# A change to a kernel

A Trainium2 kernel in Tile. Each change is traced through the code before it is run; then its result is given, and at the end why.

## The inputs

From the reference program:

~~~python
D_MODEL = 2048
BATCH = 1
SEQ = 256
DEPTH = 1
HEAD_DIM = 128
N_ATTN_HEADS = 8
ATTN_W = N_ATTN_HEADS * HEAD_DIM
DILATED_PATTERNS = ((128, 1), (512, 4), (2048, 16))
BAND_BLOCK = 128
N_GLA_HEADS = 4
GLA_DK = 128
GLA_DV = 256
GLA_KW = N_GLA_HEADS * GLA_DK
GLA_VW = N_GLA_HEADS * GLA_DV
GLA_GATE_RANK = 16
GLA_TAU = 16.0
GLA_CHUNK = 64
MIX_COLS = 3 * ATTN_W + 2 * GLA_KW + 2 * GLA_VW + GLA_GATE_RANK
N_MEM = 256
N_XATTN_HEADS = 4
XATTN_W = N_XATTN_HEADS * HEAD_DIM
D_FF = 5632
ROPE_THETA = 10000.0
EPS = 1e-6
NEG = -1e30
kernel_name = "hybrid_dilated_gla_macaron_layer"
_drawn_inputs = setup_inputs
def setup_inputs(seed: int = 0) -> dict:
    key = jax.random.key(seed)
    ks = iter(jax.random.split(key, 32))
    L = DEPTH
    def w(shape, fan_in):
        return jax.random.normal(next(ks), shape, jnp.float32) * (fan_in ** -0.5)
    def gain(shape):
        return 1.0 + 0.02 * jax.random.normal(next(ks), shape, jnp.float32)
    return {
        "x": jax.random.normal(next(ks), (BATCH, SEQ, D_MODEL), jnp.float32),
        "mem": jax.random.normal(next(ks), (BATCH, N_MEM, D_MODEL), jnp.float32),
        "ffn1_norm": gain((L, D_MODEL)),
        "ffn1_w_gate": w((L, D_MODEL, D_FF), D_MODEL),
        "ffn1_w_up": w((L, D_MODEL, D_FF), D_MODEL),
        "ffn1_w_down": w((L, D_FF, D_MODEL), D_FF),
        "mix_norm": gain((L, D_MODEL)),
        "w_in": w((L, D_MODEL, MIX_COLS), D_MODEL),
        "attn_q_norm": gain((L, HEAD_DIM)),
        "attn_k_norm": gain((L, HEAD_DIM)),
        "gla_w_gate2": w((L, GLA_GATE_RANK, GLA_KW), GLA_GATE_RANK),
        "gla_b_gate2": 0.01 * jax.random.normal(next(ks), (L, GLA_KW), jnp.float32),
        "gla_out_norm": gain((L, GLA_DV)),
        "w_out": w((L, ATTN_W + GLA_VW, D_MODEL), ATTN_W + GLA_VW),
        "xattn_norm": gain((L, D_MODEL)),
        "mem_norm": gain((L, D_MODEL)),
        "xattn_w_q": w((L, D_MODEL, XATTN_W), D_MODEL),
        "xattn_w_k": w((L, D_MODEL, XATTN_W), D_MODEL),
        "xattn_w_v": w((L, D_MODEL, XATTN_W), D_MODEL),
        "xattn_q_norm": gain((L, HEAD_DIM)),
        "xattn_k_norm": gain((L, HEAD_DIM)),
        "xattn_w_o": w((L, XATTN_W, D_MODEL), XATTN_W),
        "ffn2_norm": gain((L, D_MODEL)),
        "ffn2_w_gate": w((L, D_MODEL, D_FF), D_MODEL),
        "ffn2_w_up": w((L, D_MODEL, D_FF), D_MODEL),
        "ffn2_w_down": w((L, D_FF, D_MODEL), D_FF),
    }
def setup_inputs(seed=0):
    import zlib
    import numpy as np
    out = dict(_drawn_inputs(seed))
    spreads = {}
    factors = {'ffn1_norm': 5.372,
     'mix_norm': 3.38,
     'attn_q_norm': 8.0,
     'attn_k_norm': 8.0,
     'gla_b_gate2': 8.0,
     'gla_out_norm': 7.755,
     'xattn_norm': 8.0,
     'mem_norm': 8.0,
     'xattn_q_norm': 8.0,
     'xattn_k_norm': 8.0,
     'ffn2_norm': 7.815}
    for name, (base, spread) in spreads.items():
        noise = np.random.default_rng([zlib.crc32(name.encode()), seed]).standard_normal(out[name].shape)
        drawn = base * np.exp(spread * noise) if base else spread * noise
        out[name] = __import__('jax').numpy.asarray(drawn.astype(out[name].dtype))
    for name, factor in factors.items():
        out[name] = (out[name] * factor).astype(out[name].dtype)
    return out
~~~

## The kernel

This version passes the check below. Parts that the changes do not touch are left out, as marked.

~~~python
from contextlib import ExitStack
import concourse.bass as bass
import concourse.tile as tile
from concourse import mybir
from concourse.masks import make_identity
from concourse._compat import with_exitstack
F32 = mybir.dt.float32
F32R = mybir.dt.float32r
U32 = mybir.dt.uint32
AF = mybir.ActivationFunctionType
ALU = mybir.AluOpType
AX = mybir.AxisListType
PSUM = bass.MemoryType.PSUM
P = 128
S = 256
TT = S // P
D = 2048
NC = D // 512
FF = 5632
NF = FF // 512
EPS = 1e-6
NEG = 1e30
HD = 128
CH = 64
WPRI = 200
WARM = 10
PR0 = 10
PR1 = 9
ATT = 4
XK = 7
MEML = 3
SCD = 1
SCI = 1
ROPE = 8
XPRI = 170
MEM0 = 2
MEMS = 3
UB = 36
SB = 6
FRAW = 3
FWB = 3
PARTS = ((0, 1, 2, 3), (4, 5, 6, 7), (8, 9, 10))
@with_exitstack
def layer_kernel(ctx: ExitStack, tc: tile.TileContext, A: dict, out: bass.AP):
    nc = tc.nc
    V, SC, G, PE, SY = nc.vector, nc.scalar, nc.gpsimd, nc.tensor, nc.sync
    con = ctx.enter_context(tc.tile_pool(name="con", bufs=1))
    wp = ctx.enter_context(tc.tile_pool(name="wp", bufs=3))
    ws = ctx.enter_context(tc.tile_pool(name="ws", bufs=FWB))
    sp = ctx.enter_context(tc.tile_pool(name="sp", bufs=SB))
    st = ctx.enter_context(tc.tile_pool(name="st", bufs=16))
    pa = ctx.enter_context(tc.tile_pool(name="pa", bufs=4, space=PSUM))
    pm = ctx.enter_context(tc.tile_pool(name="pm", bufs=4, space=PSUM))
    phase = {}
    def open_phase(name, half_step):
        phase.update(half_step=half_step, loads=0,
                     pool=tc.alloc_tile_pool(name=name, bufs=1, reuse_waits="tile"))
    def close_phase():
        phase["pool"].release()
    def U(shape, dt, name):
        return phase["pool"].tile(shape, dt, tag="u", name=name, bufs=UB)
    def FT(tag, bufs, shape, dt, name):
        return phase["pool"].tile(shape, dt, tag=tag, name=name, bufs=bufs)
    def W2(shape, name, dt=F32):
        return sp.tile(shape, dt, tag="w", name=name)
    def ST(n, name):
        return st.tile([P, n], F32, tag="st", name=name)
    def PM(shape, name):
        return pm.tile(shape, F32, tag="ps", name=name)
    pend = []
    def later(n, fn):
        pend.append([n, fn])
    def tick():
        due = []
        for e in pend:
            e[0] -= 1
            if e[0] <= 0:
                due.append(e)
        for e in due:
            pend.remove(e)
            e[1]()
    gain = con.tile([P, 82], F32, name="gain")
    xload, wload = [], []
    open_phase("half1", True)
    with tc.high_priority(100000):
        SY.dma_start(gain, A["gains"])
        for g in range(3):
            raw = wp.tile([P, 4, 512], F32, tag="raw", name="raw")
            wload.append(raw)
            step = 2 if g else 1
            xr = FT("h", 8, [P, 4, S], F32, "xr")
            xload.append(xr)
            for k in range(0, 4, step):
                SY.dma_start(xr[:, k:k + step], A["xT"][g, :, k:k + step])
                SY.dma_start(raw[:, k:k + step], A["ffn1_w_gate"][0, g, :, k:k + step])
    xs = [con.tile([P, TT, 512], F32, name=f"x{c}") for c in range(NC)]
    def load(W, c, g):
        if wload:
            return wload.pop(0)
        kn, n = W.shape[-2:]
        with tc.high_priority(WPRI):
            phase["loads"] += 1
            if phase["half_step"] and phase["loads"] % 2:
                raw = FT("raw", FRAW, [P, kn, n], F32, "raw")
            else:
                raw = wp.tile([P, kn, n], F32, tag="raw", name="raw")
            SY.dma_start(raw, W[c, g])
        return raw
    def split(wh, wl, src):
        SC.copy(wh, src)
        V.tensor_sub(wl, src, wh.bitcast(F32))
    def split_tiles(kn, n):
        return tuple(ws.tile([P, kn, n], F32R, tag=x, name=x) for x in ("wh", "wl"))
    def wgroup(W, c, g, fine=None):
        raw = load(W, c, g)
        n = W.shape[-1]
        kn = W.shape[-2]
        with tc.high_priority(WPRI):
            wh, wl = split_tiles(kn, n)
            for i in range(kn if fine else 1):
                d = slice(i, i + 1) if fine else slice(0, kn)
                if fine:
                    fine(i)
                split(wh[:, d], wl[:, d], raw[:, d])
        ks = [(kn * g + kk, wh[:, kk], wl[:, kk]) for kk in range(kn)]
        yield ks[:kn // 2]
        yield ks[kn // 2:]
    def mm3(acc, lhs, half, first, last, ts=range(TT), seeded=False):
        for t in ts:
            for i, (k, wh, wl) in enumerate(half):
                lh, ll = lhs(k, t)
                PE.matmul(acc[t], lh, wh, start=first and i == 0, stop=False, skip_group_check=seeded)
                PE.matmul(acc[t], lh, wl, start=False, stop=False, skip_group_check=seeded)
                PE.matmul(acc[t], ll, wh, start=False, stop=last and i == len(half) - 1, skip_group_check=seeded)
    def sums_of(ga, gb, put):
        (ah, al), (bh, bl) = ga, gb
        fa, fb = (FT("h", 8, [P, 4, S], F32, n) for n in ("fa", "fb"))
        V.tensor_add(fa, ah.bitcast(F32), al.bitcast(F32))
        V.tensor_add(fb, bh.bitcast(F32), bl.bitcast(F32))
        t0, t1 = slice(0, P), slice(P, S)
        sa, sb = (FT("h", 8, [P, 2, 4, P], F32, n) for n in ("sa", "sb"))
        V.tensor_sub(sa[:, 0], fa[:, :, t1], fb[:, :, t1])
        V.tensor_sub(sa[:, 1], sa[:, 0], fa[:, :, t0])
        V.tensor_sub(sb[:, 0], fa[:, :, t0], fa[:, :, t1])
        V.tensor_add(sb[:, 1], fb[:, :, t0], sa[:, 1])
        for i, x in enumerate((sa, sb)):
            split(*put(i), x)
    def product(acc, lhs, w, start):
        wh, wl = w
        first = start
        for i, j, w in ((0, 0, wh), (1, 0, wh), (0, 1, wl)):
            for k in range(4):
                PE.matmul(acc, lhs(k)[i], w[:, k], start=first, stop=j == 1 and k == 3, skip_group_check=not start)
                first = False
        tick()
    def strassen(Wl, cl, Wr, cr, lhs, ab, sums, groups):
        a, b = ab
        ral, rar = load(Wl, cl, a), load(Wr, cr, a)
        rbr, rbl = load(Wr, cr, b), load(Wl, cl, b)
        def parts(src):
            with tc.high_priority(WPRI):
                wh, wl = split_tiles(4, 512)
                split(wh, wl, src)
            return wh, wl
        def add(dst, x, y):
            with tc.high_priority(WPRI):
                V.tensor_add(dst, x, y)
        def accumulate(dst, x):
            with tc.high_priority(WPRI):
                G.dma_start(dst, x, accum_op=ALU.add)
        def of(g, t):
            return lambda k: lhs(4 * g + k, t)
        def s_(i):
            return lambda k: tuple(x[:, i, k] for x in sums)
        x, y = PM([P, 512], "x"), PM([P, 512], "y")
        c0l, c0r, c1r = (pa.tile([P, 512], F32, tag="acc", name="acc") for _ in range(3))
        product(x, of(a, 0), parts(ral), True)
        with tc.high_priority(WPRI):
            SC.copy(c0l, x)
        add(ral, ral, rar)
        accumulate(rar, rbr)
        product(y, s_(0), parts(ral), True)
        with tc.high_priority(WPRI):
            ys = W2([P, 512], "ys")
            SC.copy(ys, y)
        add(ral, ral, rbr)
        product(x, s_(1), parts(ral), False)
        with tc.high_priority(WPRI):
            V.tensor_sub(c0r, ys, x)
        product(c0l, of(b, 0), parts(rbl), False)
        accumulate(ral, rbl)
        product(x, s_(2), parts(rar), False)
        with tc.high_priority(WPRI):
            V.tensor_sub(c1r, ys, x)
        product(c0r, s_(3), parts(rbr), False)
        accs = ((c0l, x), (c0r, c1r))
        for i, g in enumerate(groups):
            for acc, W, c in zip(accs, (Wl, Wr), (cl, cr)):
                for h, half in enumerate(wgroup(W, c, g)):
                    mm3(acc, lhs, half, False, i == len(groups) - 1 and h == 1, seeded=True)
                    tick()
                if i == 0 and W is Wl and c == cl:
                    product(x, of(b, 1), parts(ral), False)
        return accs
    def proj(W, c, lhs, groups, fine=None, last=False):
        n = W.shape[-1]
        acc = [pa.tile([P, n], F32, tag="acc", name="acc") for _ in range(TT)]
        groups = list(groups)
        for i, g in enumerate(groups):
            if fine and i:
                fine(4 * i)
            if last and i == len(groups) - 1:
                both = [w for half in wgroup(W, c, g) for w in half]
                for t in range(TT):
                    mm3(acc, lhs, both, i == 0, True, (t,))
                break
            for h, half in enumerate(wgroup(W, c, g, fine if i == 0 else None)):
                mm3(acc, lhs, half, i == 0 and h == 0, i == len(groups) - 1 and h == 1)
                tick()
        return acc
    def split_from_psum(hi, lo, ps):
        SC.copy(hi, ps)
        V.tensor_sub(lo, ps, hi.bitcast(F32))
    xT = {}
    def xtiles(c):
        hi = con.tile([P, 4, S], F32R, name=f"xTh{c}", tag=f"xTh{c}")
        lo = con.tile([P, 4, S], F32R, name=f"xTl{c}", tag=f"xTl{c}")
        xT[c] = (hi, lo)
        return hi, lo
    def packed_load(src, k0, n):
        xr = U([P, n, S], F32, "xr")
        SY.dma_start(xr, src[k0 // 4, :, k0 % 4:k0 % 4 + n])
        return xr
    def packed(xr, k0, n, hi, lo, g0):
        if n == 1:
            SC.activation(xr[:, 0], xr[:, 0], AF.Copy, scale=gain[:, g0 + k0:g0 + k0 + 1])
        else:
            G.tensor_tensor(xr, xr, gain[:, g0 + k0:g0 + k0 + n].unsqueeze(2).broadcast_to([P, n, S]), op=ALU.mult)
        SC.copy(hi, xr)
        V.tensor_sub(lo, xr, hi.bitcast(F32))
    def sumsq(c, src, ss):
        for t in range(TT):
            junk = W2([P, 512], "junk")
            SC.activation(junk, src[:, t], AF.Square, accum_out=ss[:, t, c:c + 1])
    def norm_chunk(c, src, g0, ss):
        sumsq(c, src, ss)
        def turn():
            hi, lo = xtiles(c)
            for t in range(TT):
                tp = PM([P, 4, P], "tp")
                for j in range(4):
                    PE.transpose(tp[:, j], src[:, t, j * P:(j + 1) * P], ident)
                xg = W2([P, 4, P], "xg")
                V.tensor_tensor(xg, tp, gain[:, g0 + 4 * c:g0 + 4 * c + 4].unsqueeze(2).broadcast_to([P, 4, P]),
                                op=ALU.mult)
                sl = slice(t * P, (t + 1) * P)
                SC.copy(hi[:, :, sl], xg)
                V.tensor_sub(lo[:, :, sl], xg, hi[:, :, sl].bitcast(F32))
        later(1, turn)
    def lhs_x(k, t):
        hi, lo = xT[k // 4]
        sl = slice(t * P, (t + 1) * P)
        return hi[:, k % 4, sl], lo[:, k % 4, sl]
    def rpow(dst, src):
        G.tensor_tensor(dst, src, mhalf[:, :src.shape[1]], op=ALU.pow)
    def rstd_of(ss, name):
        tot = ST(TT, name + "t")
        V.tensor_reduce(tot, ss, axis=AX.X, op=ALU.add)
        ms = ST(TT, name + "m")
        V.tensor_scalar(ms, tot, 1.0 / D, EPS, op0=ALU.mult, op1=ALU.add)
        r = con.tile([P, TT], F32, name=name)
        rpow(r, ms)
        return r
    def new_ss(name):
        return con.tile([P, TT, NC], F32, name=name)
    def ffn(pre, r, after, fine=None, last=False):
        wg, wu, wd = (A[f"{pre}_w_{n}"] for n in ("gate", "up", "down"))
        hT = {}
        def turn(f, hs):
            hi, lo = (FT("h", 8, [P, 4, S], F32R, n) for n in ("hTh", "hTl"))
            for t in range(TT):
                tp = PM([P, 4, P], "tp")
                for j in range(4):
                    PE.transpose(tp[:, j], hs[t][:, j * P:(j + 1) * P], ident)
                sl = slice(t * P, (t + 1) * P)
                split_from_psum(hi[:, :, sl], lo[:, :, sl], tp)
            hT[f] = (hi, lo)
        def lhs_h(k, t):
            sl = slice(t * P, (t + 1) * P)
            return tuple(p[:, k % 4, sl] for p in hT[k // 4])
        sums = None
        for part in PARTS:
            for f in part:
                if sums is None:
                    gate = proj(wg, f, lhs_x, range(4), fine)
                    if callable(r):
                        r = r()
                else:
                    gate, upv = strassen(wg, f, wu, f, lhs_x, (0, 1), sums, (2, 3))
                sg = []
                with tc.high_priority(WPRI):
                    for t in range(TT):
                        s = W2([P, 512], "sg")
                        SC.activation(s, gate[t], AF.Silu, scale=r[:, t:t + 1])
                        sg.append(s)
                if sums is None:
                    sums = tuple(FT(n, 1, [P, 4, 4, P], F32R, n) for n in ("sh", "sl"))
                    sums_of(xT[0], xT[1], lambda i: tuple(p[:, 2 * i:2 * i + 2] for p in sums))
                    upv = proj(wu, f, lhs_x, range(4))
                hs = []
                with tc.high_priority(WPRI):
                    for t in range(TT):
                        h = W2([P, 512], "h")
                        V.scalar_tensor_tensor(h, upv[t], r[:, t:t + 1], sg[t], op0=ALU.mult, op1=ALU.mult)
                        hs.append(h)
                later(2, lambda f=f, hs=hs: turn(f, hs))
            end = part is PARTS[-1]
            for c in range(NC):
                acc = proj(wd, c, lhs_h, part, last=last and end and c == NC - 1)
                for t in range(TT):
                    V.scalar_tensor_tensor(xs[c][:, t], acc[t], 0.5, xs[c][:, t], op0=ALU.mult, op1=ALU.add)
                if end:
                    after(c)
    def head_scale(acc, r, r2, t, scale_in, sign, name):
        sq = W2([P, 4, HD], "sq")
        SC.activation(sq, acc.rearrange("p (h d) -> p h d", d=HD), AF.Square)
        ss = ST(4, name + "s")
        V.tensor_reduce(ss, sq, axis=AX.X, op=ALU.add)
        ms = ST(4, name + "m")
        a, b = (1.0, HD * EPS) if scale_in else (1.0 / HD, EPS)
        V.tensor_scalar(ms, ss, r2[:, t:t + 1], None, op0=ALU.mult)
        V.tensor_scalar(ms, ms, a, b, op0=ALU.mult, op1=ALU.add)
        rs = ST(4, name + "r")
        rpow(rs, ms)
        f = ST(4, name + "f")
        V.tensor_scalar(f, rs, r[:, t:t + 1], sign, op0=ALU.mult, op1=ALU.mult)
        return f
    def squared(r, name):
        r2 = con.tile([P, TT], F32, name=name)
        V.tensor_mul(r2, r, r)
        return r2
    mhalf = con.tile([P, P], F32, name="mhalf")
# ... lines 343 to 347 left out
        PE.matmul(wps, mhalf, mhalf, start=True, stop=True)
    ident = con.tile([P, P], F32, name="ident")
    make_identity(nc, ident)
    def first(k):
        if k < 4:
            if k == 0:
# ... lines 354 to 358 left out
        else:
            with tc.high_priority(WPRI):
# ... lines 361 to 363 left out
                else:
                    xr = FT("h", 8, [P, 4, S], F32, "xr")
                    SY.dma_start(xr, A["xT"][k // 4])
                for j in (0, 2):
                    packed(xr[:, j:j + 2], k + j, 2, hi[:, j:j + 2], lo[:, j:j + 2], 0)
    def load_x():
        ss1 = new_ss("ss1")
        for c in range(NC):
            with tc.high_priority(XPRI - 34 * c):
                SY.dma_start(xs[c], A["x"][0, :, c * 512:(c + 1) * 512].rearrange("(t p) d -> p t d", p=P))
            sumsq(c, xs[c], ss1)
        return rstd_of(ss1, "r1")
    ss2 = new_ss("ss2")
    ffn("ffn1", load_x, lambda c: norm_chunk(c, xs[c], 16, ss2), fine=first)
    r2 = rstd_of(ss2, "r2")
    close_phase()
    open_phase("middle", False)
    win = A["w_in"]
    r2sq = squared(r2, "r2sq")
    rq = con.tile([P, TT], F32, name="rq")
    V.tensor_scalar(rq, r2, float(HD) ** -0.5, None, op0=ALU.mult)
    graw = U([P, 16, 16], F32, "graw")
    SY.dma_start(graw, A["w_rank"])
    ghl = U([P, 16, 32], F32R, "ghl")
    SC.copy(ghl[:, :, 0:16], graw)
    V.tensor_sub(ghl[:, :, 16:32], graw, ghl[:, :, 0:16].bitcast(F32))
    wg2 = U([33, 512], F32, "wg2")
    SY.dma_start(wg2, A["w_rank2"])
    glrT = U([33, S], F32, "glrT")
    G.memset(glrT[32:33, :], 1.0)
    keep = U([P, P], F32, "keep")
    G.memset(keep, 1.0)
    G.memset(keep.rearrange("p (c j) -> p c j", j=CH)[:, :, 0:1], 0.0)
    hm = con.tile([P, 2], F32, name="hm")
    G.memset(hm, 0.0)
    G.memset(hm[0:CH, 0:1], 1.0)
    G.memset(hm[CH:P, 1:2], 1.0)
    cm = U([P, P], U32, "cm")
    SY.dma_start(cm, A["c_chunk"])
    gon = U([P, 256], F32, "gon")
    SY.dma_start(gon, A["gla_out_norm"][0].partition_broadcast(P))
    cnt = U([P, 384], F32, "cnt")
    SY.dma_start(cnt, A["c_count"])
    off = U([P, 384], F32, "off")
    SY.dma_start(off, A["c_mask"])
    def per_t(name):
        return [U([P, 4, P], F32, name) for _ in range(TT)]
    eb, enb, edec = per_t("eb"), per_t("enb"), per_t("edec")
    qeT, keT, kdT = per_t("qeT"), per_t("keT"), per_t("kdT")
    def gated(which, c):
        acc = proj(win, c, lhs_x, range(4))
        sc_ = []
        for t in range(TT):
            qs = U([P, 512], F32, "qs")
            SC.activation(qs, acc[t], AF.Copy, scale=(rq if which == "q" else r2)[:, t:t + 1])
            sc_.append(qs)
        def turn():
            for t in range(TT):
                tp = PM([P, 4, P], "tp")
                for j in range(4):
                    PE.transpose(tp[:, j], sc_[t][:, j * P:(j + 1) * P], ident)
                if which == "q":
                    V.tensor_mul(qeT[t], tp, eb[t])
                else:
                    V.tensor_mul(keT[t], tp, enb[t])
                    V.tensor_mul(kdT[t], tp, edec[t])
        return turn
    q_turn = gated("q", 6)
    r2b = con.tile([P, TT, 32], F32, name="r2b")
    V.tensor_copy(r2b, r2.unsqueeze(2).broadcast_to([P, TT, 32]))
    gps = PM([32, S], "gps")
    for k in range(16):
        hi, lo = xT[k // 4]
        PE.matmul(gps, ghl[:, k], hi[:, k % 4], start=(k == 0), stop=False)
        PE.matmul(gps, ghl[:, k], lo[:, k % 4], start=False, stop=(k == 15))
    rps = PM([32, S], "rps")
    for t in range(TT):
        PE.matmul(rps[:, t * P:(t + 1) * P], r2b[:, t], ident, start=True, stop=True)
    rrow = W2([32, S], "rrow")
    SC.copy(rrow, rps)
    V.tensor_mul(glrT[0:32, :], gps, rrow)
    def decays():
        zps, lzs = [], []
        for t in range(TT):
            zp = PM([P, 4, P], "zp")
            for h in range(4):
                PE.matmul(zp[:, h], wg2[:, h * P:(h + 1) * P], glrT[:, t * P:(t + 1) * P], start=True, stop=True)
            zps.append(zp)
        for t in range(TT):
            lz = U([P, 4, P], F32, "lz")
            SC.activation(lz, zps[t], AF.Abs)
            lzs.append(lz)
        for t in range(TT):
            SC.activation(lzs[t], lzs[t], AF.Exp, scale=-1.0)
        for t in range(TT):
            SC.activation(lzs[t], lzs[t], AF.Ln, bias=1.0)
        for t in range(TT):
            la = U([P, 4, P], F32, "la")
            V.scalar_tensor_tensor(la, zps[t], 0.0, lzs[t], op0=ALU.min, op1=ALU.subtract)
            cb = U([P, 4, P], F32, "cb")
            for h in range(4):
                V.tensor_tensor_scan(cb[:, h], keep, la[:, h], 0.0, op0=ALU.mult, op1=ALU.add)
            cb4 = cb.rearrange("p h (c j) -> p (h c) j", j=CH)
            bd = U([P, 8, CH], F32, "bd")
            V.tensor_tensor(bd, cb4[:, :, CH - 1:CH].broadcast_to([P, 8, CH]), cb4, op=ALU.subtract)
            SC.activation(eb[t], cb, AF.Exp, scale=1.0 / 16.0)
            SC.activation(enb[t], cb, AF.Exp, scale=-1.0 / 16.0)
            SC.activation(edec[t].rearrange("p h (c j) -> p (h c) j", j=CH), bd, AF.Exp, scale=1.0 / 16.0)
    later(1, decays)
    later(7, q_turn)
    k_turn = gated("k", 7)
    kd = []
    def kd_turn():
        for t in range(TT):
            tp = PM([P, 4, P], "tp")
            for j in range(4):
                PE.transpose(tp[:, j], kdT[t][:, j], ident)
            for c in range(2 if t == 0 else 1):
                k_ = U([P, 4, P], F32, "kd")
                SC.activation(k_, tp, AF.Copy, scale=hm[:, c:c + 1])
                kd.append(k_)
    at = per_t("at")
    for t in range(TT):
        G.memset(at[t], 0.0)
    def gated_scores():
        for t in range(TT):
            ap = PM([P, 4, P], "ap")
            for h in range(4):
                PE.matmul(ap[:, h], keT[t][:, h], qeT[t][:, h], start=True, stop=True)
            V.copy_predicated(at[t], cm.unsqueeze(1).broadcast_to([P, 4, P]), ap)
    later(1, k_turn)
    later(3, gated_scores)
    later(4, kd_turn)
    vg = [[U([P, 512], F32, "vg") for _ in range(TT)] for _ in range(2)]
    og = [[U([P, 512], F32, "og") for _ in range(TT)] for _ in range(2)]
    sts = {}
    orr = {}
    def states(p2):
        for c in range(3):
            t, j = c // 2, c % 2
            dsp = PM([P, 2, 256], "dsp")
            for hh in range(2):
                PE.matmul(dsp[:, hh], kd[c][:, 2 * p2 + hh], vg[p2][t][:, hh * 256:hh * 256 + 256], start=True, stop=True)
            sh = U([P, 2, 256], F32, "sh")
            if c == 0:
                SC.copy(sh, dsp)
            else:
                for hh in range(2):
                    V.scalar_tensor_tensor(sh[:, hh], sts[p2, c - 1][:, hh],
                                           eb[t][:, 2 * p2 + hh, j * CH + CH - 1:j * CH + CH], dsp[:, hh],
                                           op0=ALU.mult, op1=ALU.add)
            sts[p2, c] = sh
    def outputs(p2):
        oss = ST(4, "oss")
        for t in range(TT):
            op = PM([P, 2, 256], "op")
            for hh in range(2):
                h = 2 * p2 + hh
                PE.matmul(op[:, hh], at[t][:, h], vg[p2][t][:, hh * 256:hh * 256 + 256], start=True, stop=True)
                for c in (2 * t, 2 * t + 1):
                    if c:
                        rows = slice((c % 2) * CH, (c % 2) * CH + CH)
                        PE.matmul(op[rows, hh], qeT[t][:, h, rows], sts[p2, c - 1][:, hh], start=False,
                                  stop=False, skip_group_check=True)
            SC.copy(og[p2][t], op.rearrange("p a b -> p (a b)"))
            for hh in range(2):
                junk = W2([P, 256], "junk")
                SC.activation(junk, og[p2][t][:, hh * 256:hh * 256 + 256], AF.Square,
                              accum_out=oss[:, 2 * t + hh:2 * t + hh + 1])
        om = ST(4, "om")
        V.tensor_scalar(om, oss, 1.0 / 256, EPS, op0=ALU.mult, op1=ALU.add)
        rr = con.tile([P, 4], F32, name=f"orr{p2}")
        rpow(rr, om)
        orr[p2] = rr
    for p2 in range(2):
        acc = proj(win, 8 + p2, lhs_x, range(4))
        for t in range(TT):
            SC.activation(vg[p2][t], acc[t], AF.Copy, scale=r2[:, t:t + 1])
        later(1, lambda p2=p2: states(p2))
        later(3, lambda p2=p2: outputs(p2))
    mT = {}
    def gate_turn(p2, o2s):
        for t in range(TT):
            hi = U([P, 4, P], F32R, "mTh")
            lo = U([P, 4, P], F32R, "mTl")
            tp = PM([P, 4, P], "tp")
            for j in range(4):
                PE.transpose(tp[:, j], o2s[t][:, j * P:(j + 1) * P], ident)
            split_from_psum(hi, lo, tp)
            mT[2 + p2, t] = (hi, lo)
    for p2 in range(2):
        acc = proj(win, 10 + p2, lhs_x, range(4))
        o2s = []
        for t in range(TT):
            sr = W2([P, 2, 256], "sr")
            SC.activation(sr, acc[t].rearrange("p (a b) -> p a b", b=256), AF.Silu, scale=r2[:, t:t + 1])
            gs_ = W2([P, 2, 256], "gsr")
            G.tensor_tensor(gs_, sr, gon.unsqueeze(1).broadcast_to([P, 2, 256]), op=ALU.mult)
            o2 = U([P, 512], F32, "o2")
            for hh in range(2):
                vs = slice(hh * 256, hh * 256 + 256)
                V.scalar_tensor_tensor(o2[:, vs], og[p2][t][:, vs], orr[p2][:, 2 * t + hh:2 * t + hh + 1], gs_[:, hh],
                                       op0=ALU.mult, op1=ALU.mult)
            o2s.append(o2)
        later(2, lambda p2=p2, o2s=o2s: gate_turn(p2, o2s))
    gb = W2([P, 4, HD], "gb")
    SY.dma_start(gb.rearrange("p a d -> p (a d)"), A["rope_gains"].partition_broadcast(P))
    tab = per_t("tab")
    for t in range(TT):
        SY.dma_start(tab[t], A["c_rope"][t * P:(t + 1) * P])
        G.tensor_tensor(tab[t], tab[t], gb, op=ALU.mult)
    T = {}
    pn = {}
    def roped(which, g, i, c):
        acc = proj(win, c, lhs_x, range(4))
        qns = []
        for t in range(TT):
            f = head_scale(acc[t], r2, r2sq, t, which == "q", 1.0, which)
            un = W2([P, 4, 2, 64], "un")
            for h in range(4):
                SC.activation(un[:, h].rearrange("p s d -> p (s d)"), acc[t][:, h * HD:(h + 1) * HD], AF.Copy,
                              scale=f[:, h:h + 1])
            a_ = tab[t][:, 2 * i].unsqueeze(1).broadcast_to([P, 4, HD])
            t1 = W2([P, 4, HD], "t1")
            G.tensor_tensor(t1, un.rearrange("p h s d -> p h (s d)"), a_, op=ALU.mult)
            t2 = W2([P, 4, 2, 64], "t2")
            for s in range(2):
                b_ = tab[t][:, 2 * i + 1, 64 * s:64 * s + 64].unsqueeze(1).broadcast_to([P, 4, 64])
                V.tensor_tensor(t2[:, :, s], un[:, :, 1 - s], b_, op=ALU.mult)
            qn = U([P, 4, HD], F32, "qn")
            V.tensor_add(qn, t1, t2.rearrange("p h s d -> p h (s d)"))
            qns.append(qn)
        def turn():
            for h0 in (0, 2):
                tp = PM([P, 2, TT, P], "tp")
                for j in range(2):
                    for t in range(TT):
                        PE.transpose(tp[:, j, t], qns[t][:, h0 + j], ident)
                dst = U([P, 2, S], F32, which + "T")
                SC.copy(dst, tp.rearrange("p a t d -> p a (t d)"))
                T[which, g, h0] = dst
        later(ROPE, turn)
    def scores(g, h0):
        qT, kT = T["q", g, h0], T["k", g, h0]
        for j in range(2):
            h = h0 + j
            sc = PM([P, 384], "sc")
            PE.matmul(sc[:, 0:128], qT[:, j, 0:128], kT[:, j, 0:128], start=True, stop=True)
            PE.matmul(sc[:, 128:384], qT[:, j, 128:256], kT[:, j, :], start=True, stop=True)
            s_ = W2([P, 384], "s_")
            mn = ST(2, "mn")
            den = ST(2, "den")
            p_ = W2([P, 384], "p_")
            pc = U([P, 384], F32, "pc")
            for t, sl in ((0, slice(0, 128)), (1, slice(128, 384))):
                V.tensor_tensor_reduce(s_[:, sl], sc[:, sl], off[:, sl], 1.0, 3e38, ALU.add, ALU.min, mn[:, t:t + 1])
                SC.activation(p_[:, sl], s_[:, sl], AF.Exp, bias=mn[:, t:t + 1], scale=-1.0)
                V.scalar_tensor_tensor(pc[:, sl], p_[:, sl], 1.0, cnt[:, sl], op0=ALU.mult, op1=ALU.mult,
                                       accum_out=den[:, t:t + 1])
            rd = ST(2, "rd")
            V.reciprocal(rd, den)
            for t, sl in ((0, slice(0, 128)), (1, slice(128, 384))):
                SC.activation(pc[:, sl], pc[:, sl], AF.Copy, scale=rd[:, t:t + 1])
            pn[g, h] = pc
    def probs_turn(g):
        for h in range(4):
            tp = PM([P, 3, P], "tp")
            for j in range(3):
                PE.transpose(tp[:, j], pn[g, h][:, j * P:(j + 1) * P], ident)
            pT = U([P, 3, P], F32, "pT")
            SC.copy(pT, tp)
            pn[g, h] = pT
    def attend(g, va):
        for h0 in (0, 2):
            hi = U([P, 2, S], F32R, "mTh")
            lo = U([P, 2, S], F32R, "mTl")
            op = PM([P, 2, S], "op")
            for j in range(2):
                h = h0 + j
                hs = slice(h * HD, (h + 1) * HD)
                PE.matmul(op[:, j], va[0][:, hs], pn[g, h][:, 0:2].rearrange("p a b -> p (a b)"), start=True, stop=False)
                PE.matmul(op[:, j, 128:256], va[1][:, hs], pn[g, h][:, 2], start=False, stop=True)
            split_from_psum(hi, lo, op)
            mT[g, "h", h0] = (hi, lo)
    def values(g):
        acc = proj(win, 4 + g, lhs_x, range(4))
        va = []
        for t in range(TT):
            v_ = U([P, 512], F32, "va")
            SC.activation(v_, acc[t], AF.Copy, scale=r2[:, t:t + 1])
            va.append(v_)
        later(ATT, lambda: attend(g, va))
    def lhs_m(k, t):
        g = k // 4
        if g >= 2:
            return tuple(p[:, k % 4] for p in mT[g, t])
        return tuple(p[:, k % 2, t * P:(t + 1) * P] for p in mT[g, "h", k % 4 // 2 * 2])
    roped("q", 0, 0, 0)
    roped("k", 0, 1, 2)
    later(ROPE + SCD, lambda: scores(0, 0))
    later(ROPE + SCD + SCI, lambda: scores(0, 2))
    roped("q", 1, 0, 1)
    later(PR0, lambda: probs_turn(0))
    roped("k", 1, 1, 3)
    later(ROPE + SCD, lambda: scores(1, 0))
    later(ROPE + SCD + SCI, lambda: scores(1, 2))
    ssm = new_ss("ssm")
    mm = {}
    def mem_chunk(c):
        xrs = [packed_load(A["memT"], 4 * c + j, 2) for j in (0, 2)]
        def split():
            for j in (0, 2):
                hi = U([P, 2, S], F32R, "memh")
                lo = U([P, 2, S], F32R, "meml")
                packed(xrs[j // 2], 4 * c + j, 2, hi, lo, 48)
                mm[2 * c + j // 2] = (hi, lo)
        later(MEML, split)
    def mem_sq(c):
        for t in range(TT):
            mr = U([P, 512], F32, "mr")
            SY.dma_start(mr, A["mem"][0, t * P:(t + 1) * P, c * 512:(c + 1) * 512])
            junk = W2([P, 512], "junk")
            SC.activation(junk, mr, AF.Square, accum_out=ssm[:, t, c:c + 1])
    def lhs_mem(k, t):
        return tuple(p[:, k % 2, t * P:(t + 1) * P] for p in mm[k // 2])
    for c in range(NC):
        later(MEM0 + MEMS * c, lambda c=c: mem_chunk(c))
    values(0)
    later(PR1, lambda: probs_turn(1))
    values(1)
    for c in range(NC):
        later(1 + c, lambda c=c: mem_sq(c))
    def heads_T(acc, r, rsq, which, gcol, n):
        uns = []
        for t in range(TT):
# ... lines 699 to 702 left out
            uns.append(un)
        def turn():
            for h0 in (0, 2):
                tp = PM([P, 2, TT, P], "tp")
                for j in range(2):
                    for t in range(TT):
                        PE.transpose(tp[:, j, t], uns[t][:, h0 + j], ident)
                dst = U([P, 2, S], F32, which + "T")
                SC.activation(dst, tp.rearrange("p a t d -> p a (t d)"), AF.Copy, scale=gain[:, gcol:gcol + 1])
                T["x" + which, h0] = dst
        later(n, turn)
    acc = proj(A["xattn_w_k"], 0, lhs_mem, range(4))
# ... lines 715 to 719 left out
        acc = proj(A["w_out"], c, lhs_m, (2, 3, 0, 1))
# ... lines 721 to 725 left out
    acc = proj(A["xattn_w_q"], 0, lhs_x, range(4))
# ... lines 727 to 744 left out
    def xprobs_turn(h0):
        for h in (h0, h0 + 1):
            tp = PM([P, 2, TT, P], "tp")
            for t in range(TT):
                for j in range(2):
                    PE.transpose(tp[:, j, t], xp[h][:, t, j * P:(j + 1) * P], ident)
            pT = U([P, 2, S], F32, "pT")
            SC.copy(pT, tp.rearrange("p a b c -> p a (b c)"))
            xp[h] = pT
# ... lines 754 to 758 left out
    def xattend(h0, vm):
        hi = U([P, 2, S], F32R, "oh")
        lo = U([P, 2, S], F32R, "ol")
        op = PM([P, 2, S], "op")
        for a in range(2):
            for j in range(2):
                PE.matmul(op[:, a], vm[:, j, a * HD:(a + 1) * HD], xp[h0 + a][:, j], start=(j == 0), stop=(j == 1))
        split_from_psum(hi, lo, op)
        ox[h0 // 2] = (hi, lo)
    def lhs_o(k, t):
        return tuple(p[:, k % 2, t * P:(t + 1) * P] for p in ox[k // 2])
    for hv in range(2):
        acc = proj(A["xattn_w_v"], hv, lhs_mem, range(2))
# ... lines 772 to 777 left out
    for c in range(0, NC, 2):
        pair = (c, c + 1)
        acc = {d: [pa.tile([P, 512], F32, tag="acc", name="acc") for _ in range(TT)] for d in pair}
        gens = {d: wgroup(wo, d, 0) for d in pair}
        for h in range(2):
            for d in pair:
                mm3(acc[d], lhs_o, next(gens[d]), h == 0, h == 1)
                tick()
        for d in pair:
            for t in range(TT):
                V.tensor_add(xs[d][:, t], acc[d][t], xs[d][:, t])
            norm_chunk(d, xs[d], 64, ss4)
    r4 = rstd_of(ss4, "r4")
    close_phase()
    def store(c):
        for t in range(TT):
            SC.dma_start(out[0, t * P:(t + 1) * P, c * 512:(c + 1) * 512], xs[c][:, t])
    open_phase("half2", True)
    ffn("ffn2", r4, store, last=True)
    close_phase()
    assert not pend
def _pack(w, n=512):
    import numpy as np
    w = np.asarray(w)
    kn = 2048 // n
    K, N = w.shape
    return np.ascontiguousarray(w.reshape(K // (P * kn), kn, P, N // n, n).transpose(3, 0, 2, 1, 4))
def _columns(x):
    import numpy as np
    return np.ascontiguousarray(np.asarray(x).T.reshape(NC, 4, P, S).transpose(0, 2, 1, 3))
def _layouts(a):
    import numpy as np
# ... lines 810 to 837 left out
    cnt = np.zeros((S, S), np.float32)
    for w, r in ((128, 1), (512, 4), (2048, 16)):
        cnt += (j <= i) & ((i - j) % r == 0) & ((i - j) // r <= w // r)
    cnt = np.concatenate([cnt[:P, :P], cnt[P:]], axis=1)
# ... lines 842 to 845 left out
def kernel(**inputs):
# ... lines 847 to 853 left out
    for name, a in list(_layouts(inputs).items()) + list(_constants().items()):
        a = _np.ascontiguousarray(a)
        arrays[f"in_{name}_dram"] = a
        args[name] = nc.dram_tensor(f"in_{name}_dram", a.shape, _mybir.dt.from_np(a.dtype), kind="ExternalInput").ap()
    out = nc.dram_tensor("out_0_dram", (1, S, D), F32, kind="ExternalOutput").ap()
# ... lines 859 to 863 left out
~~~

## The check

Each version is built for the chip and then run in the instruction-level simulator with its race detector on. The run must end, and the outputs must be finite and agree with the reference within bounds. A version can fail by a data race, a semaphore race, a deadlock, NaN or inf, wrong values, a read of memory that it has not written, or a refusal by the build. The simulator fills memory that was never written with NaN and refuses most reads of bytes that still belong to an earlier tile. Tile gives a tile its slot at its first write; tiles of one tag take their slots in the order in which the code first writes them, while other ready work may be reordered; a deadlock over slots is found when the kernel is built.

## Change 1, to the kernel above

~~~diff
--- before.py
+++ after.py
@@ -35,7 +35,8 @@
 XPRI = 170
 MEM0 = 2
 MEMS = 3
-UB = 36
+UB = 16
+MB = 12
 SB = 6
 FRAW = 3
 FWB = 3
@@ -48,19 +49,27 @@
     wp = ctx.enter_context(tc.tile_pool(name="wp", bufs=3))
     ws = ctx.enter_context(tc.tile_pool(name="ws", bufs=FWB))
     sp = ctx.enter_context(tc.tile_pool(name="sp", bufs=SB))
+    sm = ctx.enter_context(tc.tile_pool(name="sm", bufs=4))
     st = ctx.enter_context(tc.tile_pool(name="st", bufs=16))
     pa = ctx.enter_context(tc.tile_pool(name="pa", bufs=4, space=PSUM))
     pm = ctx.enter_context(tc.tile_pool(name="pm", bufs=4, space=PSUM))
     phase = {}
-    def open_phase(name, half_step):
-        phase.update(half_step=half_step, loads=0,
-                     pool=tc.alloc_tile_pool(name=name, bufs=1, reuse_waits="tile"))
+    def open_phase(name, raws):
+        phase.update(raws=raws, loads=0, pool=tc.alloc_tile_pool(name=name, bufs=1, reuse_waits="tile"))
     def close_phase():
         phase["pool"].release()
+    def open_stage(name, raws):
+        phase.update(raws=raws, loads=0, stage=tc.alloc_tile_pool(name=name, bufs=1, reuse_waits="tile"))
+    def close_stage():
+        phase.pop("stage").release()
     def U(shape, dt, name):
         return phase["pool"].tile(shape, dt, tag="u", name=name, bufs=UB)
     def FT(tag, bufs, shape, dt, name):
-        return phase["pool"].tile(shape, dt, tag=tag, name=name, bufs=bufs)
+        return phase.get("stage", phase["pool"]).tile(shape, dt, tag=tag, name=name, bufs=bufs)
+    def MT(shape, dt, name):
+        return phase["stage"].tile(shape, dt, tag="m", name=name, bufs=MB)
+    def S4(shape, dt, name):
+        return sm.tile(shape, dt, tag="s", name=name)
     def W2(shape, name, dt=F32):
         return sp.tile(shape, dt, tag="w", name=name)
     def ST(n, name):
@@ -81,7 +90,7 @@
             e[1]()
     gain = con.tile([P, 82], F32, name="gain")
     xload, wload = [], []
-    open_phase("half1", True)
+    open_phase("half1", FRAW)
     with tc.high_priority(100000):
         SY.dma_start(gain, A["gains"])
         for g in range(3):
@@ -100,8 +109,8 @@
         kn, n = W.shape[-2:]
         with tc.high_priority(WPRI):
             phase["loads"] += 1
-            if phase["half_step"] and phase["loads"] % 2:
-                raw = FT("raw", FRAW, [P, kn, n], F32, "raw")
+            if phase["raws"] and phase["loads"] % 2 == 0:
+                raw = FT("raw", phase["raws"], [P, kn, n], F32, "raw")
             else:
                 raw = wp.tile([P, kn, n], F32, tag="raw", name="raw")
             SY.dma_start(raw, W[c, g])
@@ -132,19 +141,29 @@
                 PE.matmul(acc[t], lh, wh, start=first and i == 0, stop=False, skip_group_check=seeded)
                 PE.matmul(acc[t], lh, wl, start=False, stop=False, skip_group_check=seeded)
                 PE.matmul(acc[t], ll, wh, start=False, stop=last and i == len(half) - 1, skip_group_check=seeded)
-    def sums_of(ga, gb, put):
+    def sums_of(ga, gb, scratch):
         (ah, al), (bh, bl) = ga, gb
-        fa, fb = (FT("h", 8, [P, 4, S], F32, n) for n in ("fa", "fb"))
+        fa, fb, sa, sb = scratch()
         V.tensor_add(fa, ah.bitcast(F32), al.bitcast(F32))
         V.tensor_add(fb, bh.bitcast(F32), bl.bitcast(F32))
         t0, t1 = slice(0, P), slice(P, S)
-        sa, sb = (FT("h", 8, [P, 2, 4, P], F32, n) for n in ("sa", "sb"))
         V.tensor_sub(sa[:, 0], fa[:, :, t1], fb[:, :, t1])
         V.tensor_sub(sa[:, 1], sa[:, 0], fa[:, :, t0])
         V.tensor_sub(sb[:, 0], fa[:, :, t0], fa[:, :, t1])
         V.tensor_add(sb[:, 1], fb[:, :, t0], sa[:, 1])
-        for i, x in enumerate((sa, sb)):
-            split(*put(i), x)
+        sums = []
+        for x in (sa, sb):
+            h, l = (S4([P, 2, 4, P], F32R, n) for n in ("sh", "sl"))
+            split(h, l, x)
+            sums.append((h, l))
+        return sums
+    def h_scratch():
+        return tuple(FT("h", 8, s, F32, n) for n, s in
+                     (("fa", [P, 4, S]), ("fb", [P, 4, S]), ("sa", [P, 2, 4, P]), ("sb", [P, 2, 4, P])))
+    def raw_scratch():
+        f = wp.tile([P, 2, 4, S], F32, tag="raw", name="f")
+        d = wp.tile([P, 2, 2, 4, P], F32, tag="raw", name="s")
+        return f[:, 0], f[:, 1], d[:, 0], d[:, 1]
     def product(acc, lhs, w, start):
         wh, wl = w
         first = start
@@ -171,7 +190,7 @@
         def of(g, t):
             return lambda k: lhs(4 * g + k, t)
         def s_(i):
-            return lambda k: tuple(x[:, i, k] for x in sums)
+            return lambda k: tuple(x[:, i % 2, k] for x in sums[i // 2])
         x, y = PM([P, 512], "x"), PM([P, 512], "y")
         c0l, c0r, c1r = (pa.tile([P, 512], F32, tag="acc", name="acc") for _ in range(3))
         product(x, of(a, 0), parts(ral), True)
@@ -228,7 +247,7 @@
         xT[c] = (hi, lo)
         return hi, lo
     def packed_load(src, k0, n):
-        xr = U([P, n, S], F32, "xr")
+        xr = MT([P, n, S], F32, "xr")
         SY.dma_start(xr, src[k0 // 4, :, k0 % 4:k0 % 4 + n])
         return xr
     def packed(xr, k0, n, hi, lo, g0):
@@ -304,8 +323,7 @@
                         SC.activation(s, gate[t], AF.Silu, scale=r[:, t:t + 1])
                         sg.append(s)
                 if sums is None:
-                    sums = tuple(FT(n, 1, [P, 4, 4, P], F32R, n) for n in ("sh", "sl"))
-                    sums_of(xT[0], xT[1], lambda i: tuple(p[:, 2 * i:2 * i + 2] for p in sums))
+                    sums = sums_of(xT[0], xT[1], h_scratch)
                     upv = proj(wu, f, lhs_x, range(4))
                 hs = []
                 with tc.high_priority(WPRI):
@@ -374,10 +392,15 @@
             sumsq(c, xs[c], ss1)
         return rstd_of(ss1, "r1")
     ss2 = new_ss("ss2")
-    ffn("ffn1", load_x, lambda c: norm_chunk(c, xs[c], 16, ss2), fine=first)
+    mixs = []
+    def normed(c):
+        norm_chunk(c, xs[c], 16, ss2)
+        if c == 1:
+            later(3, lambda: mixs.extend(sums_of(xT[0], xT[1], raw_scratch)))
+    ffn("ffn1", load_x, normed, fine=first)
     r2 = rstd_of(ss2, "r2")
     close_phase()
-    open_phase("middle", False)
+    open_phase("middle", 0)
     win = A["w_in"]
     r2sq = squared(r2, "r2sq")
     rq = con.tile([P, TT], F32, name="rq")
@@ -391,27 +414,24 @@
     SY.dma_start(wg2, A["w_rank2"])
     glrT = U([33, S], F32, "glrT")
     G.memset(glrT[32:33, :], 1.0)
-    keep = U([P, P], F32, "keep")
+    small = U([P, 512], F32, "small")
+    keep, gon, cm = small[:, 0:P], small[:, P:3 * P], small[:, 3 * P:].bitcast(U32)
     G.memset(keep, 1.0)
     G.memset(keep.rearrange("p (c j) -> p c j", j=CH)[:, :, 0:1], 0.0)
     hm = con.tile([P, 2], F32, name="hm")
     G.memset(hm, 0.0)
     G.memset(hm[0:CH, 0:1], 1.0)
     G.memset(hm[CH:P, 1:2], 1.0)
-    cm = U([P, P], U32, "cm")
     SY.dma_start(cm, A["c_chunk"])
-    gon = U([P, 256], F32, "gon")
     SY.dma_start(gon, A["gla_out_norm"][0].partition_broadcast(P))
-    cnt = U([P, 384], F32, "cnt")
-    SY.dma_start(cnt, A["c_count"])
-    off = U([P, 384], F32, "off")
-    SY.dma_start(off, A["c_mask"])
     def per_t(name):
         return [U([P, 4, P], F32, name) for _ in range(TT)]
     eb, enb, edec = per_t("eb"), per_t("enb"), per_t("edec")
     qeT, keT, kdT = per_t("qeT"), per_t("keT"), per_t("kdT")
-    def gated(which, c):
-        acc = proj(win, c, lhs_x, range(4))
+    open_stage("pairs", FRAW)
+    def pair(cl, cr):
+        return strassen(win, cl, win, cr, lhs_x, (0, 1), mixs, (2, 3))
+    def gated(which, acc):
         sc_ = []
         for t in range(TT):
             qs = U([P, 512], F32, "qs")
@@ -428,20 +448,20 @@
                     V.tensor_mul(keT[t], tp, enb[t])
                     V.tensor_mul(kdT[t], tp, edec[t])
         return turn
-    q_turn = gated("q", 6)
     r2b = con.tile([P, TT, 32], F32, name="r2b")
     V.tensor_copy(r2b, r2.unsqueeze(2).broadcast_to([P, TT, 32]))
-    gps = PM([32, S], "gps")
-    for k in range(16):
-        hi, lo = xT[k // 4]
-        PE.matmul(gps, ghl[:, k], hi[:, k % 4], start=(k == 0), stop=False)
-        PE.matmul(gps, ghl[:, k], lo[:, k % 4], start=False, stop=(k == 15))
-    rps = PM([32, S], "rps")
-    for t in range(TT):
-        PE.matmul(rps[:, t * P:(t + 1) * P], r2b[:, t], ident, start=True, stop=True)
-    rrow = W2([32, S], "rrow")
-    SC.copy(rrow, rps)
-    V.tensor_mul(glrT[0:32, :], gps, rrow)
+    def rank():
+        gps = PM([32, S], "gps")
+        for k in range(16):
+            hi, lo = xT[k // 4]
+            PE.matmul(gps, ghl[:, k], hi[:, k % 4], start=(k == 0), stop=False)
+            PE.matmul(gps, ghl[:, k], lo[:, k % 4], start=False, stop=(k == 15))
+        rps = PM([32, S], "rps")
+        for t in range(TT):
+            PE.matmul(rps[:, t * P:(t + 1) * P], r2b[:, t], ident, start=True, stop=True)
+        rrow = W2([32, S], "rrow")
+        SC.copy(rrow, rps)
+        V.tensor_mul(glrT[0:32, :], gps, rrow)
     def decays():
         zps, lzs = [], []
         for t in range(TT):
@@ -469,9 +489,10 @@
             SC.activation(eb[t], cb, AF.Exp, scale=1.0 / 16.0)
             SC.activation(enb[t], cb, AF.Exp, scale=-1.0 / 16.0)
             SC.activation(edec[t].rearrange("p h (c j) -> p (h c) j", j=CH), bd, AF.Exp, scale=1.0 / 16.0)
-    later(1, decays)
-    later(7, q_turn)
-    k_turn = gated("k", 7)
+    later(3, rank)
+    later(6, decays)
+    acc_q, acc_k = pair(6, 7)
+    q_turn, k_turn = gated("q", acc_q), gated("k", acc_k)
     kd = []
     def kd_turn():
         for t in range(TT):
@@ -491,9 +512,10 @@
             for h in range(4):
                 PE.matmul(ap[:, h], keT[t][:, h], qeT[t][:, h], start=True, stop=True)
             V.copy_predicated(at[t], cm.unsqueeze(1).broadcast_to([P, 4, P]), ap)
-    later(1, k_turn)
-    later(3, gated_scores)
-    later(4, kd_turn)
+    later(1, q_turn)
+    later(2, k_turn)
+    later(4, gated_scores)
+    later(5, kd_turn)
     vg = [[U([P, 512], F32, "vg") for _ in range(TT)] for _ in range(2)]
     og = [[U([P, 512], F32, "og") for _ in range(TT)] for _ in range(2)]
     sts = {}
@@ -535,12 +557,11 @@
         rr = con.tile([P, 4], F32, name=f"orr{p2}")
         rpow(rr, om)
         orr[p2] = rr
-    for p2 in range(2):
-        acc = proj(win, 8 + p2, lhs_x, range(4))
+    for p2, acc in enumerate(pair(8, 9)):
         for t in range(TT):
             SC.activation(vg[p2][t], acc[t], AF.Copy, scale=r2[:, t:t + 1])
-        later(1, lambda p2=p2: states(p2))
-        later(3, lambda p2=p2: outputs(p2))
+        later(1 + p2, lambda p2=p2: states(p2))
+        later(4 + p2, lambda p2=p2: outputs(p2))
     mT = {}
     def gate_turn(p2, o2s):
         for t in range(TT):
@@ -551,8 +572,7 @@
                 PE.transpose(tp[:, j], o2s[t][:, j * P:(j + 1) * P], ident)
             split_from_psum(hi, lo, tp)
             mT[2 + p2, t] = (hi, lo)
-    for p2 in range(2):
-        acc = proj(win, 10 + p2, lhs_x, range(4))
+    for p2, acc in enumerate(pair(10, 11)):
         o2s = []
         for t in range(TT):
             sr = W2([P, 2, 256], "sr")
@@ -565,7 +585,11 @@
                 V.scalar_tensor_tensor(o2[:, vs], og[p2][t][:, vs], orr[p2][:, 2 * t + hh:2 * t + hh + 1], gs_[:, hh],
                                        op0=ALU.mult, op1=ALU.mult)
             o2s.append(o2)
-        later(2, lambda p2=p2, o2s=o2s: gate_turn(p2, o2s))
+        later(2 + p2, lambda p2=p2, o2s=o2s: gate_turn(p2, o2s))
+    cnt = U([P, 384], F32, "cnt")
+    SY.dma_start(cnt, A["c_count"])
+    off = U([P, 384], F32, "off")
+    SY.dma_start(off, A["c_mask"])
     gb = W2([P, 4, HD], "gb")
     SY.dma_start(gb.rearrange("p a d -> p (a d)"), A["rope_gains"].partition_broadcast(P))
     tab = per_t("tab")
@@ -574,8 +598,7 @@
         G.tensor_tensor(tab[t], tab[t], gb, op=ALU.mult)
     T = {}
     pn = {}
-    def roped(which, g, i, c):
-        acc = proj(win, c, lhs_x, range(4))
+    def roped(which, g, i, acc):
         qns = []
         for t in range(TT):
             f = head_scale(acc[t], r2, r2sq, t, which == "q", 1.0, which)
@@ -602,7 +625,7 @@
                 dst = U([P, 2, S], F32, which + "T")
                 SC.copy(dst, tp.rearrange("p a t d -> p a (t d)"))
                 T[which, g, h0] = dst
-        later(ROPE, turn)
+        later(ROPE + i, turn)
     def scores(g, h0):
         qT, kT = T["q", g, h0], T["k", g, h0]
         for j in range(2):
@@ -658,23 +681,25 @@
         if g >= 2:
             return tuple(p[:, k % 4] for p in mT[g, t])
         return tuple(p[:, k % 2, t * P:(t + 1) * P] for p in mT[g, "h", k % 4 // 2 * 2])
-    roped("q", 0, 0, 0)
-    roped("k", 0, 1, 2)
-    later(ROPE + SCD, lambda: scores(0, 0))
-    later(ROPE + SCD + SCI, lambda: scores(0, 2))
-    roped("q", 1, 0, 1)
-    later(PR0, lambda: probs_turn(0))
-    roped("k", 1, 1, 3)
-    later(ROPE + SCD, lambda: scores(1, 0))
-    later(ROPE + SCD + SCI, lambda: scores(1, 2))
+    for g in range(2):
+        for i, acc in enumerate(pair(g, 2 + g)):
+            roped("qk"[i], g, i, acc)
+        later(ROPE + 1 + SCD, lambda g=g: scores(g, 0))
+        later(ROPE + 1 + SCD + SCI, lambda g=g: scores(g, 2))
+    later(3, lambda: probs_turn(0))
+    close_stage()
+    open_stage("memory", 0)
     ssm = new_ss("ssm")
     mm = {}
     def mem_chunk(c):
         xrs = [packed_load(A["memT"], 4 * c + j, 2) for j in (0, 2)]
         def split():
             for j in (0, 2):
-                hi = U([P, 2, S], F32R, "memh")
-                lo = U([P, 2, S], F32R, "meml")
+                if c < 2:
+                    both = S4([P, 2, 2, S], F32R, "memhl")
+                    hi, lo = both[:, 0], both[:, 1]
+                else:
+                    hi, lo = (MT([P, 2, S], F32R, n) for n in ("memh", "meml"))
                 packed(xrs[j // 2], 4 * c + j, 2, hi, lo, 48)
                 mm[2 * c + j // 2] = (hi, lo)
         later(MEML, split)
@@ -788,11 +813,12 @@
                 V.tensor_add(xs[d][:, t], acc[d][t], xs[d][:, t])
             norm_chunk(d, xs[d], 64, ss4)
     r4 = rstd_of(ss4, "r4")
+    close_stage()
     close_phase()
     def store(c):
         for t in range(TT):
             SC.dma_start(out[0, t * P:(t + 1) * P, c * 512:(c + 1) * 512], xs[c][:, t])
-    open_phase("half2", True)
+    open_phase("half2", FRAW)
     ffn("ffn2", r4, store, last=True)
     close_phase()
     assert not pend
~~~

### Trace

1. Diff in order.
   - UB goes 36→16 and MB=12 is new.
   - Pool `sm` is new, with 4 slots.
   - `open_phase` takes `raws`; `open_stage`/`close_stage`, `MT` and `S4` are new; `FT` prefers the stage pool.
   - The parity in `load` flips.
   - `sums_of` returns S4 tiles; its scratch comes from tag `h` or from `wp`'s `raw`.
   - `s_` is re-indexed.
   - `packed_load` uses MT.
   - `normed` builds `mixs`.
   - keep, gon and cm share tile `small`; cnt and off move later.
   - `rank` becomes deferred.
   - The projections 6/7, 8/9, 10/11, 0/2 and 1/3 become `strassen` pairs.
   - Delays of the turns change, and `probs_turn(0)` becomes `later(3, ...)`.
   - Memory chunks 0 and 1 use S4.
   - A stage "pairs" and a stage "memory" are opened and closed.

2. Space. Is the total above the passing one?
   - Half phase: the old `sh`/`sl` took 2×8192 = 16384 bytes; `sm` takes 4×4096 = 16384.
   - Middle: old 36×2048 = 73728. New 16384 + 16×2048 + the larger of 12×2048 and 3×8192 (both 24576) = 73728.
   - Both are equal to the passing code, so no growth.

3. Operands.
   - `small[:, 3 * P:].bitcast(U32)` is 128 words of SBUF for cm, and gon is 256 words. The three views are disjoint and each is written before it is read.
   - `f` is 2·4·256·4 = 8192 bytes and `d` is 2·2·4·128·4 = 8192, matching a `raw` slot.
   - `x[:, i % 2, k] for x in sums[i // 2]` gives [P,P], with i=0,1 from sa and i=2,3 from sb, as before.

4. `mixs` before first use. Each `wd` proj of the last part ticks 3×2 = 6 times. `norm_chunk(1)`'s turn runs at tick 1 of the c=2 projection and the sums at tick 3, so xT[0] and xT[1] are the new ones and the list is full before `pair(6, 7)`. xT[3] is made at tick 1 of that pair, and `rank` runs at tick 3. That order holds.

5. Seeded PSUM. `SC.copy(c0l, x)` followed by `product(..., False)` adds only if the written bits are set (the Trainium skill, "PSUM — Partial Sum Buffer"). The `pa` banks were last used by 512-wide accumulators of ffn1, and the pairs run before the 256-wide `xattn_w_v`, so every column's bit is set. `x` and `y` open with start=True. `if i == 0 and W is Wl and c == cl` is true once, since cl≠cr.

6. Loads in a pair. ral and rbr sit in `wp`, rar and rbl in the stage's `raw`; 2 of 3 each. At the group loads only ral must stay. That fits.

7. S4. The four ffn1 sums end with f=10; `mixs` takes four until `pair(1, 3)`; then chunks 0 and 1 take 2+2. No moment needs a fifth.

8. Tag `u`, 16 slots of 2048 bytes. How many tiles are live, in code order, up to `pair(8, 9)`?
   - After `rank`: wg2, glrT, small = 3. `decays` peaks at 11 and leaves small, eb2, enb2, edec2 = 7.
   - qs×4 and at×2 make 13. `q_turn` peaks at 14, `k_turn` at 15.
   - After `gated_scores` and `kd_turn`: small, eb2, at2, qeT2, kd3 = 10. vg×4 makes 14.

9. `states(0)` at tick 1 of `pair(10, 11)`: sh(0,0) is the 15th, sh(0,1) the 16th, sh(0,2) the 17th. Stuck? kd[0]'s last reader is the `dsp` matmul of `states(1)`, which writes PSUM and needs no `u` slot. PM then holds x, dsp(0,2), y and dsp(1,0), exactly 4. kd[0] frees, and kd[1], kd[2] and eb[0] free the next ones alike. It gets through only because other ready work may move ahead. `outputs` starts from 15; vg[0][0] and sts[0, 0] free before og[0][0] is written.

10. Gates.
    - og4 and small are replaced by o2×4; with cnt, off and tab2 that is 8.
    - The two `gate_turn` calls write `hi`, `lo` per t: 8 tiles mT[2..3, t], and free o2. Live: cnt, off, tab2, mT8 = 12.
    - `lhs_m` reads mT only in the `w_out` projections, so those 8 stay.

11. `pair(0, 2)` results: qn×4 makes 16. In `pair(1, 3)`, tick 8: `dst` is the 17th, but both transposes (x, tp, tp in PM) free the two qns. Tick 9 goes the same way. Ticks 10 and 11: the two `sc` matmuls of a pair free qT and kT, and pc takes those. Live: cnt, off, tab2, mT8, pc4 = 16.

12. `roped` for g=1 wants qn×4. The transposes of `probs_turn(0)` can run early into PM and free pc tiles, and tab frees after its last multiply for k. All four qns can be placed. Then come pT×4 at tick 3 of `values(0)`. Demand is cnt, off, mT8, qn4, pT4 = 18, so pT h2 and h3 wait. Their `tp` tiles hold 2 PM slots; `turn` for q (tick 8) needs 2 more, which fits, and frees qn q. pT h2 and h3 are placed: 16.

13. qT(1) h0=0 and h0=2 are next in tag order (tick 8, the last tick of `values(0)`: 4 groups × 2). The k turn's transposes (tick 9) may run ahead, with tp a, b, c, d filling PM, and free qn k. qT×2 are placed. Live: cnt, off, mT8, pT4, qT2 = 16.

14. Next in tag order: `v_ = U([P, 512], F32, "va")` of `values(0)`, written after its projection, so before anything from tick 9. Who can give it a slot?
    - cnt and off: read by `scores(1, ...)` at ticks 10 and 11, which need kT(1). kT(1) is first written at tick 9, behind va in the tag.
    - mT8: read by `w_out`, whose operands also include `attend`'s outputs.
    - pT×4 of g=0: read only by `attend(0, va)`, which needs va itself.
    - qT×2: read only by `scores(1, ...)`, again behind kT(1).

    No holder can end before va[0] is written. Reordering does not help here, since every release needs either va or a tile first written after it in the same tag.

15. Is the count safe against a mistake? `cnt` and `off` are read for g=1 by `off[:, sl]` and `cnt[:, sl]`. mT is 2 (p2) × 2 (t) × 2 (hi/lo) = 8. pT is one for each of four heads. qT is one for each h0. 2+8+4+2 = 16 = UB, so va[0] is the 17th. With 36 slots the passing code had room. The left-out lines between `xattn_w_k` and `w_out` come after this point in code order and cannot be first writers ahead of va.

16. Remaining places. In MT, mem chunks add 2 `xr` each, and chunks 2 and 3 four hi/lo each: 8 plus the xr tiles in flight, within 12. Stage pools are released in stack order, and the raw tiles are consumed within their groups.

17. Weighing. Operands, space and sums hold; the steps up to 13 survive by running ahead. Step 14 is a closed cycle on every schedule: va[0] waits for a `u` slot, pT waits for `attend(0)`, which waits for va, and qT, cnt and off wait for kT, which waits behind va. The forecast is a slot deadlock, expected to be found at the build.

Verdict before the run: it deadlocks (chance of passing: 7 in 100).

### Result

The version deadlocked.

~~~text
DeadlockException: Deadlock detected!
Tile va_6863 (needed by I-6864, InstActivation from kernel.py::676) is waiting for a slot of tag 'u' of pool 'middle' (bufs=16); all of that tag's slots are held by cnt_5830, mTh_5890, mTh_5899, mTh_5927, mTh_5936, mTl_5891, mTl_5900, mTl_5928, mTl_5937, off_5832, pT_6733, pT_6739, pT_6745, pT_6751, qT_6842, qT_6849.
Tile acc_7121 (needed by I-7129, InstMatmult from kernel.py::141) is waiting for a slot of tag 'acc' (without tag= or offset=, a tile's tag is its name) of pool 'pa' (bufs=4); all of that tag's slots are held by acc_6675, acc_6676, acc_6867, acc_6868.
Tile wh_7289 (needed by I-7291, InstTensorCopy from kernel.py::119) is waiting for a slot of tag 'wh' (without tag= or offset=, a tile's tag is its name) of pool 'ws' (bufs=3); all of that tag's slots are held by wh_7125, wh_7195, wh_7259.
Tile raw_7420 (needed by I-7421, InstDMACopy from kernel.py::116) is waiting for a slot of tag 'raw' (without tag= or offset=, a tile's tag is its name) of pool 'wp' (bufs=3); all of that tag's slots are held by raw_7287, raw_7360, raw_7390.
If the tiles on a line above must be live at the same time, raise bufs= for their tag or give some of them another tag.
  line 885, in kernel: with _tile.TileContext(nc) as tc:
~~~

## Trying a fix

Steps 14 and 15 found it: va_6863 is the 17th tile of tag `u` in pool `middle` (bufs=16), and the 16 holders are the ones step 15 counts. One slot would leave kT waiting, so four move from the stages to `u`.

~~~diff
--- before.py
+++ after.py
@@ -36,6 +36,6 @@
 MEM0 = 2
 MEMS = 3
-UB = 16
-MB = 12
+UB = 20
+MB = 8
 SB = 6
 FRAW = 3
@@ -248,5 +248,5 @@
         return hi, lo
     def packed_load(src, k0, n):
-        xr = MT([P, n, S], F32, "xr")
+        xr = (MT if k0 < 12 else U)([P, n, S], F32, "xr")
         SY.dma_start(xr, src[k0 // 4, :, k0 % 4:k0 % 4 + n])
         return xr
@@ -429,5 +429,5 @@
     eb, enb, edec = per_t("eb"), per_t("enb"), per_t("edec")
     qeT, keT, kdT = per_t("qeT"), per_t("keT"), per_t("kdT")
-    open_stage("pairs", FRAW)
+    open_stage("pairs", 2)
     def pair(cl, cr):
         return strassen(win, cl, win, cr, lhs_x, (0, 1), mixs, (2, 3))
~~~

cnt, off, mT8, pT4, qT2, kT2 and va2 make exactly 20. Tag `m` needs 8 for chunks 2 and 3, since the last `xr` pair uses `u`, where cnt and off free. Space stays 20×2048 + 16384 + 16384 = 73728. Two raw slots hold rar and rbl until their products, and group loads follow. Later `u` equals the old 36 less 16 memory tiles. The risk is zero slack around ticks 9 to 12 and 17, and left-out lines. Chance of passing: 80 in 100.

The patched version passed the check.

The pass confirms that 20 `u` slots, 8 `m` slots and 2 stage `raw` slots suffice; it was not run on a chip, and no run tested the hunks singly. The patch cures the fault for the check, adding capacity and no order. It gives up the third stage `raw` slot of the pairs and four `m` slots of the memory stage, and with them some room for early loads.

## Why change 1 failed

Tiles of one tag are first written in code order, a rule given in the check's statement, so no other ready work could carry kT past `va`. Before the change, the 36 slots protected these lines, and the change cut them to 16. It also moved the turn that writes kT of g=1 from the last tick of `values(0)`, ahead of `va`, to one tick later with `later(ROPE + i, turn)`. Putting kT back ahead of `va` would not be enough with 16 slots: cnt, off, mT8, pT4 and qT2 already hold all 16, and kT[0] would be the tile that waits.

On a chip. The build stops while the instructions are being ordered, so no program exists and nothing reaches a chip.

The trace in hindsight. Step 14 decided it, with steps 10 to 13 supplying the holders. Step 8 is false in "`decays` peaks at 11": wg2, glrT, lz and la end before the last exponentials are written, and cb ends with enb, before edec is written, so 8 slots are enough (small, three tiles of t=0, and for t=1 bd, eb, enb and then cb or edec). It is also false in "`q_turn` peaks at 14, `k_turn` at 15". The transposes finish with each qs before the multiply writes its result, and enb[t] ends with keT[t], so both turns need 13 slots. The totals after them, 10 and then 14, are right.

The failing build bears out steps 9 to 13: the order got past the tight spots by running ahead. The seeded PSUM sums of step 5 were not run there, since the build stopped; the patched version keeps them and passes in the simulator. Step 15 set the left-out lines aside by code order, soundly.

To carry over. When a change cuts `bufs` of a tag shared by many long-lived tiles, list the live tiles at each first write in tag order. Then ask whether any holder's last reader can run without the waiting tile or one first written behind it.
